# A change to a kernel

A Trainium2 kernel in raw Bass. Each change is traced through the code before it is run; then its result is given, and at the end why.

## The inputs

From the reference program:

~~~python
D_MODEL = 1024
BATCH = 1
SEQ = 256
DEPTH = 2
CHUNK = 64
Q_BLOCK = 128
N_A_LAYERS = DEPTH // 2
N_B_LAYERS = DEPTH - N_A_LAYERS
RWKV_HEAD = 64
RWKV_HEADS = D_MODEL // RWKV_HEAD
DECAY_LORA = 64
ICLR_LORA = 64
GATE_LORA = 160
LNX_EPS = 64e-5
MLA_HEADS = 16
QK_NOPE = 64
QK_ROPE = 32
V_HEAD = 64
Q_LORA = 384
KV_LORA = 256
ROPE_THETA = 10000.0
NEG_INF = -1e30
D_FF = 2816
CONV_W = 3
NORM_EPS = 1e-6
ROPE_THETA_2 = 500000.0
ROPE_FRACTION = 4
N_MIXERS = 2
DIFF_HEAD_DIM = 64
DIFF_HEADS = D_MODEL // (2 * DIFF_HEAD_DIM)
DIFF_V_DIM = 2 * DIFF_HEAD_DIM
DSA_HEAD_DIM = 64
DSA_HEADS = D_MODEL // DSA_HEAD_DIM
DSA_Q_RANK = D_MODEL // 4
IDX_HEADS = 8
IDX_DIM = 64
TOPK_MAX = 256
D_FF_2 = 4 * D_MODEL
N_DIFF_LAYERS = (DEPTH + 1) // 2
N_DSA_LAYERS = DEPTH // 2
_drawn_inputs = setup_inputs
def setup_inputs(seed=0):
    out = dict(first_inputs(seed))
    for name, value in second_inputs(seed + 1).items():
        if name != "x":
            out[name + "_2"] = value
    return out
def setup_inputs(seed=0):
    import zlib
    import numpy as np
    out = dict(_drawn_inputs(seed))
    spreads = {}
    factors = {'ffn_conv_b': 4.873,
     'a_w1': 6.473,
     'a_w2': 6.807,
     'norm_mix_2': 4.338,
     'norm_mlp_2': 3.507,
     'diff_q_norm_2': 8.0,
     'diff_k_norm_2': 8.0,
     'diff_lam_q1_2': 4.913,
     'diff_lam_k1_2': 8.0,
     'diff_subln_2': 5.899,
     'dsa_cq_norm_2': 7.153,
     'dsa_q_norm_2': 8.0,
     'dsa_k_norm_2': 8.0}
    for name, (base, spread) in spreads.items():
        noise = np.random.default_rng([zlib.crc32(name.encode()), seed]).standard_normal(out[name].shape)
        drawn = base * np.exp(spread * noise) if base else spread * noise
        out[name] = __import__('jax').numpy.asarray(drawn.astype(out[name].dtype))
    for name, factor in factors.items():
        out[name] = (out[name] * factor).astype(out[name].dtype)
    return out
~~~

## The kernel

This version passes the check below. Parts that the changes do not touch are left out, as marked.

~~~python
from contextlib import ExitStack
import math
import numpy as np
import concourse.bass as bass
from concourse import mybir
F32 = mybir.dt.float32
F32R = mybir.dt.float32r
I32 = mybir.dt.int32
ALU = mybir.AluOpType
ACT = mybir.ActivationFunctionType
AX_X = mybir.AxisListType.X
P = 128
T = 256
NT = T // P
D = 1024
# ... lines 16 to 22 left out
KV_LORA = 256
QK_ROPE = 32
# ... lines 25 to 58 left out
def program(nc, d, out_d):
# ... lines 60 to 63 left out
    with ctx:
# ... lines 65 to 72 left out
        def sem(name):
            return ctx.enter_context(nc.semaphore(name))
        ps = ctx.enter_context(nc.psum_tensor("ps", [P, 8, 512], F32))
# ... lines 76 to 99 left out
        def col(name, k):
            return cols[:, COL[name][0] + k:COL[name][0] + k + 1]
# ... lines 102 to 134 left out
        a_loaded = [sem("a_loaded0"), sem("a_loaded1")]
# ... lines 136 to 138 left out
        wm_rdy, sq_rdy = sem("wm_rdy"), sem("sq_rdy")
# ... lines 140 to 147 left out
        act_c = sem("act_c")
# ... lines 149 to 152 left out
        tp_rdy = sem("tp_rdy")
# ... lines 154 to 157 left out
        m_rdy = sem("m_rdy")
# ... lines 159 to 161 left out
        f1_rdy = sem("f1_rdy")
        gc_rdy = sem("gc_rdy")
        ge_rdy = sem("ge_rdy")
        h_rdy = sem("h_rdy")
# ... lines 166 to 171 stand in the diff
              ["ang", "cs",
               "sq", "rkp",
               "lc", "kkn",
# ... lines 175 to 189 left out
        uq = {n: sem("uq_" + n) for n in ["hi", "lo", "cl"]}
        hd_go = sem("hd_go")
        hd_rdy = sem("hd_rdy")
        pre = {n: sem("at_" + n) for n in
               ["tsm", "src",
# ... lines 195 to 199 left out
                "pt", "pte", "dq", "sm", "sme",
                "o", "ov",
                "dt", "dte", "sq7",
# ... lines 203 to 209 stand in the diff
        def kview(name, w):
            return d[name].rearrange("(k p) n -> p k n", p=P)
        def std(name, n0, n):
            v = kview(name, n)
            return [(0, 4, n, v[:, 0:4, n0:n0 + n]), (4 * n, 4, n, v[:, 4:8, n0:n0 + n])]
        A = []
        a_at = {}
# ... lines 217 to 225 left out
        a_at["ffn0"] = len(A)
        A += [None] * 11
        add("kvd", std("kv_w_down", 0, KV_LORA + QK_ROPE))
# ... lines 229 to 250 left out
        G0 = {"ffn0": 0, "ffn1": 11, "mlp0": 22, "mlp1": 30}
        NCH = {"ffn0": 11, "ffn1": 11, "mlp0": 8, "mlp1": 8}
# ... lines 253 to 272 left out
        def tbank(name, i):
            if name == "n0":
                return i
            return 4 + (i + {"n2": J["din"][0], "n3": J["sin"][0]}.get(name, 0)) % 4
        TI = {n: i for i, n in enumerate(["n0", "o0", "nf0", "n1", "o1", "nf1", "n2", "o2", "nm0",
                                          "n3", "o3", "nm1"])}
        LATE = {"n1": 1, "n2": 2, "n3": 3, "nm0": 0, "nm1": 0}
        XN = {n: i for i, n in enumerate([n for n in TI if n not in ("o1", "o3", *LATE)])}
        MI = {n: i for i, n in enumerate(["o0", "ffn0", "o1", "ffn1", "o2", "mlp0", "o3", "mlp1"])}
# ... lines 282 to 285 left out
        def x_at(mi, t, half=1):
# ... lines 287 to 412 left out
        def head_rows(i):
            return slice(CH * i, CH * i + CH)
# ... lines 415 to 442 left out
        h2h, h2l = over("h2h", "ringB", 4096, [P, KT, T]), over("h2l", "ringB", 6144, [P, KT, T])
        kvdh = over("kvdh", "arena", 0, [P, 2304])[:, :]
        qdh = over("qdh", "arena", 3072, [P, 3072])[:, :]
        kvuh = [over("kvuh%d" % k, "arena", a, [P, 2048])[:, :] for k, a in enumerate((18432, 14080))]
        quh = [over("quh%d" % k, "arena", a, [P, 2304])[:, :] for k, a in enumerate((3072, 16128))]
        ckvTh, ckvTl = (over("ckvTh", "arena", at_ckvT, [P, 2, T]),
# ... lines 449 to 454 stand in the diff
              (kvuh[1], kvuf[:, 2048:4096], kvul[:, 2048:4096]),
              (quh[0], ringA[:, a_qu[0], 0:2304], ringAl[:, a_qu[0], 0:2304]),
              (quh[1], ringA[:, a_qu[1], 0:2304], ringAl[:, a_qu[1], 0:2304])]
# ... lines 458 to 545 left out
        def _(sp):
# ... lines 547 to 553 left out
            def load_a(i):
# ... lines 555 to 557 left out
                for off, k, n, src in A[i]:
                    dst = ringA[:, i % 2, off:off + k * n].rearrange("p (k n) -> p k n", k=k)
                    sp.dma_start(dst, src).then_inc(a_loaded[i % 2], 16)
            def ffn_loads(w, gate_up):
                n = INST.index(w)
                a0, g0 = a_at[w], G0[w]
                def load_a(ch, par=None):
# ... lines 565 to 572 left out
                    if gate_up:
                        wi = d["ffn_w_in%d" % n].rearrange("(k p) m -> p k m", p=P)
                        for j in range(2):
                            sp.dma_start(dst[:, :, j, :], wi[:, :, bass.ds(ch * 256 + j * DFF, 256)]
                                         ).then_inc(a_loaded[ap], 16)
                    else:
                        wi = d["mlp_w1_%d" % (n - 2)].rearrange("(k p) m -> p k m", p=P)
                        dst = ringA[:, ap, :].rearrange("p (k n) -> p k n", k=KT)
                        for j in range(2):
                            sp.dma_start(dst[:, 4 * j:4 * j + 4, :],
                                         wi[:, 4 * j:4 * j + 4, bass.ds(ch * 512, 512)]
                                         ).then_inc(a_loaded[ap], 16)
                def step(ch, par):
                    bp = (g0 + par) % 2
                    if isinstance(ch, int) and ch < 2:
                        if ch == 0:
                            load_a(0)
                            load_a(1)
                            sp.wait_ge(m_rdy, 2 * MI[w])
# ... lines 592 to 636 left out
            sp.wait_ge(m_rdy, 2 * (MI["ffn0"] + 1))
# ... lines 638 to 655 left out
        def _(pe):
            mm = nc.tensor.matmul
            def wait_a(i):
                pe.wait_ge(a_loaded[i % 2], 32 * (i // 2 + 1))
            def turn_heads(name, half):
# ... lines 661 to 666 left out
                for t in range(NT):
                    for k in range(4 * half, 4 * half + 4):
# ... lines 669 to 671 left out
                        if t == 1 and k % 2:
                            last.then_inc(tp_rdy, 1)
            def turn16(name):
                for t in range(NT):
                    if name in XN:
                        pe.wait_ge(xn_rdy, 2 * XN[name] + t + 1)
                    for k in range(KT):
# ... lines 679 to 694 left out
                        if t == 1 and k % 2:
                            last.then_inc(tp_rdy, 1)
            def turn_tokens():
                rdy = 2 * XN["o0"]
                for c in range(NCK):
                    if c == NCK - 1:
                        keep(2, 0)
                    pe.wait_ge(*((wk["gx"], 1), (xn_rdy, rdy + 1), (wk["gx"], 2), (xn_rdy, rdy + 2))[c])
                    for p in range(KT):
# ... lines 704 to 709 left out
                        if c == NCK - 1 and p % 2:
                            last.then_inc(tp_rdy, 1)
# ... lines 712 to 717 left out
            def wait_hT(name):
                pe.wait_ge(hv_rdy, 4 * (TI[name] + 1))
                pe.wait_ge(ha_rdy, 4 * (TI[name] + 1))
# ... lines 721 to 738 left out
            def split_slot(a, banks, name=None, done=None, between=None, inside=None,
                           second_heads=None):
                n = A[a][0][2]
                for half in range(2):
                    ks = range(4 * half, 4 * half + 4)
                    pe.wait_ge(ah_rdy, 2 * SPLIT[a] + half + 1)
                    def product(t, left, right, start=False, stop=False, ready=None, ks=ks):
                        for k in ks:
                            if ready is not None and name and t == 0 and k % 2 == 0:
                                pe.wait_ge(ready, 4 * TI[name] + k // 2 + 1)
                            ins = mm(ps[:, banks[t], 0:n], left[:, k, t * P:(t + 1) * P],
                                     right[:, half, (k % 4) * n:(k % 4) * n + n],
                                     start=(start and k == 0), stop=(stop and k == KT - 1))
                        return ins
                    if done is m_rdy and half == 1:
                        pe.wait_ge(al_rdy, 2 * SPLIT[a] + half + 1)
                        for t in range(NT):
                            product(t, hTh, Ah)
                            product(t, hTl, Ah)
                            product(t, hTh, Al, stop=True).then_inc(m_rdy, 1)
# ... lines 759 to 788 left out
            def out_proj(n):
                a = a_at["wo%d" % n]
                mi = MI["o%d" % n]
                if mi:
                    pe.wait_ge(x_done, x_at(mi - 1, 1))
# ... lines 794 to 800 left out
            def ffn(w, nf):
                n = INST.index(w)
                g0 = G0[w]
                def first_of_all():
                    pe.wait_ge(ah_rdy, S0[w] + 1)
                    pe.wait_ge(al_rdy, S0[w] + 1)
                    for k in range(KT):
                        if k % 2 == 0:
                            pe.wait_ge(ha_rdy, 4 * TI[n_in] + k // 2 + 1)
# ... lines 810 to 813 left out
                    for k in range(KT):
                        if k % 2 == 0:
                            pe.wait_ge(hv_rdy, 4 * TI[n_in] + k // 2 + 1)
# ... lines 817 to 819 left out
                    last.then_inc(f1_rdy, 1)
                def first(ch, half, single=False):
# ... lines 822 to 842 left out
                    last.then_inc(f1_rdy, 1)
                def second_pair(ch):
                    parts = ((hidh, Bh), (hidh, Bl), (hidl, Bh))
                    def product(half, t, c_):
                        for i in range(3):
                            hb, wb = parts[i]
                            ins = mm(ps[:, 2 * t + c_, :], hb[:, half, t * P:t * P + P],
                                     wb[:, half, c_ * 512:c_ * 512 + 512],
                                     start=False, stop=(half == 1 and i == 2))
                        return ins
                    pe.wait_ge(bl_rdy, ch * 2 + (2 * g0 + 1))
                    pe.wait_ge(h_rdy, ch * 2 + (2 * g0 + 1))
                    product(0, 0, 0)
                    product(0, 0, 1)
                    product(0, 1, 0)
                    if w == "ffn1":
# ... lines 859 to 865 stand in the diff
                        product(0, 1, 1).then_inc(b_used, 1)
                    product(1, 1, 1).then_inc(m_rdy, 1)
                def second(ch, half, first_one=False, last_one=False):
                    pe.wait_ge(bl_rdy, ch * 2 + (2 * g0 + half + 1))
# ... lines 870 to 874 left out
                    for t in range(NT):
# ... lines 876 to 878 left out
                        for n, (f, i, c_) in enumerate(order):
# ... lines 880 to 886 left out
                            if last_one and t and nf == 2 and n == 5:
                                last.then_inc(half_rdy, 1)
                        if last_one:
                            last.then_inc(m_rdy, 1)
                    if not last_one:
                        last.then_inc(b_used, 1)
                n_in = {"ffn0": "nf0", "ffn1": "nf1", "mlp0": "nm0", "mlp1": "nm1"}[w]
                first_of_all()
                first(0, 1)
                second(0, 0, first_one=True)
                def step(ch, par):
                    if isinstance(ch, int) and ch == 0:
                        return
                    first(ch, 0)
                    second(ch + -1, 1)
                    first(ch, 1, single=isinstance(ch, int) and ch == NCH[w] - 1)
                    if nf == 1 and isinstance(ch, int) and ch == NCH[w] - 1:
# ... lines 904 to 1009 left out
            def key_part(s, q, part):
                w, v, rdy = ((kwh[:, s % 2, :], kxh, kp["wh"]), (kwl[s % 2][:, :], kxh, kp["wl"]),
                             (kwh[:, s % 2, :], kxl, None))[part]
                if rdy is not None:
                    pe.wait_ge(rdy, s + 1)
# ... lines 1015 to 1115 left out
            for u, name in ORDER:
# ... lines 1117 to 1210 left out
                elif (u, name) == (7, "h2"):
# ... lines 1212 to 1220 left out
            ffn("ffn0", 1)
# ... lines 1222 to 1229 left out
            def down(i, b0, w, hi, lo, hi_rdy, lo_rdy):
                n0 = 0 if i == 0 else 4 * TI["n1"]
                wh = MW[i][0].rearrange("p (k n) -> p k n", k=KT)
                wl = MW[i][2].rearrange("p (k n) -> p k n", k=KT)
                pe.wait_ge(*((dn["hi"], 1), (dn["hq"], 1))[i])
                rest, low = (hi, wl, None), (lo, wh, lo_rdy)
                parts = ((hi, wh, hi_rdy), rest, low) if i == 0 else ((hi, wh, hi_rdy), low, rest)
                for part in parts:
                    left, right, rdy = part
                    if rdy is None:
                        if i == 1:
                            small_turn(0, m_ckvn, 2, 1)
                        pe.wait_ge(dn["lo"], i + 1)
# ... lines 1243 to 1249 stand in the diff
                        if part is parts[2]:
                            last.then_inc(dn["pe"], 1)
            def up(j0, w, cols_, hi, lo, wh, wl, n):
                for left, right, rdy in ((hi, wh, None), (lo, wh, dn["tl"]), (hi, wl, dn["lo"])):
                    if rdy is not None:
                        pe.wait_ge(rdy, n[0] if rdy is dn["tl"] else n[1])
                    for j in range(4):
                        if rdy is None:
# ... lines 1258 to 1284 left out
            def attend(layer, qt, kt, v, dv, softs, values=None, behind_first=None,
                       tail=None):
                _, pr, pT = soft(softs)
                diff = layer == 1
                per = 2 if diff else 1
                u0, h0 = 16 * layer, [0, 16, 24][layer]
# ... lines 1291 to 1481 left out
            pe.wait_ge(uq["lo"], 2)
# ... lines 1483 to 1511 left out
        def _(act):
            chain = [0]
            A_ = nc.scalar.activation
            def link(ins):
                chain[0] += 1
                ins.then_inc(act_c, 1)
                act.wait_ge(act_c, chain[0])
# ... lines 1519 to 1554 left out
            def turned(name, gain, gain2=None):
                n = TI[name]
                for k in range(4, 8):
                    act.wait_ge(tp_rdy, 4 * n + k // 2 + 1)
                    src = ps[:, tbank(name, k // 2), (k % 2) * T:(k % 2) * T + T]
                    if gain2:
                        A_(hT2[:, k, :], src, ACT.Copy, scale=col(gain2, k))
                    if gain:
                        A_(hT[:, k, :], src, ACT.Copy, scale=col(gain, k)).then_inc(ha_rdy, 1)
                    else:
                        nc.scalar.copy(hT[:, k, :], src).then_inc(ha_rdy, 1)
            def head_root(name, i):
                root(name, st[:, 192 + 32 * i:224 + 32 * i], st[:, 128 + 32 * i:160 + 32 * i], HD, eps)
            def square(dst, src, at, ready=None):
                ins = A_(dst, src, ACT.Square, accum_out=hs[:, at:at + 1])
                if ready is None:
                    link(ins)
                else:
                    ins.then_inc(sq_rdy, 1)
                    act.wait_ge(sq_rdy, ready)
            def part_mean(dst, at):
                link(A_(hs[:, dst:dst + 1], hs[:, at:at + 1], ACT.Identity, bias=eps, scale=1.0 / D))
            def whole_root(dst, at, part):
# ... lines 1578 to 1593 stand in the diff
                def own(t):
                    act.wait_ge(m_rdy, 2 * mi + t + 1)
                    square(ps[:, 2 * t, :], ps[:, 2 * t + 1, :], 4 * t + 2, ready=2 * mi + t + 1)
                    whole_root(10 + t, 4 * t + 2, 4 * t + 1).then_inc(msd_rdy, 1)
                def summed(t, half):
                    o = slice(512 * half, 512 * half + 512)
                    act.wait_ge(x_done, x_at(mi, t, half))
                    square(xn[:, t, o], x[:, t, o], 8 + 4 * t + 2 * half)
                    if half:
                        whole_root(2 + t, 10 + 4 * t, 9 + 4 * t).then_inc(rms_rdy, 1)
                    else:
                        part_mean(9 + 4 * t, 8 + 4 * t)
                own(0)
                summed(0, 0)
                own(1)
                summed(0, 1)
                summed(1, 0)
                summed(1, 1)
# ... lines 1612 to 1616 left out
            def turned_split(name, gain=None, pairs_=range(4)):
                n = TI[name]
                for b in pairs_:
                    act.wait_ge(tp_rdy, 4 * n + b + 1)
                    if gain is None:
                        last = nc.scalar.copy(hTh[:, 2 * b:2 * b + 2, :].rearrange("p k t -> p (k t)"),
                                              ps[:, tbank(name, b), :])
                    for k in (2 * b, 2 * b + 1) if gain else ():
                        last = A_(hTh[:, k, :], ps[:, tbank(name, b), (k % 2) * T:(k % 2) * T + T],
                                  ACT.Copy, scale=gcol(gain, k))
                    last.then_inc(ha_rdy, 1)
            def round_slot(a, half):
                act.wait_ge(a_loaded[a % 2], 32 * (a // 2 + 1))
# ... lines 1630 to 1632 left out
                nc.scalar.copy(k_half(Ah[:, half, :], a, 0), k_half(ringA[:, a % 2, :], a, half)
                               ).then_inc(ah_rdy, 1)
            def round_a(w, ch, par, half):
                a0, g0 = a_at[w], G0[w]
                ap = (a0 + par) % 2
                act.wait_ge(a_loaded[ap], ch * 16 + (32 * ((a0 + par) // 2 + 1) - 16 * par))
                if not isinstance(ch, int) or ch >= 1:
                    act.wait_ge(f1_rdy, ch * 2 + (2 * g0 + half - 1))
                nc.scalar.copy(a_split(w, Ah, half), a_half(w, ap, half)).then_inc(ah_rdy, 1)
            def round_b(w, ch, par, half):
                g0 = G0[w]
                bp, n = (g0 + par) % 2, b_len(w)
                act.wait_ge(b_loaded[bp], ch * 16 + (32 * ((g0 + par) // 2 + 1) - 16 * par))
                if not isinstance(ch, int) or ch >= 1:
                    act.wait_ge(b_used, b_used_at(w, ch + -1, half))
                nc.scalar.copy(Bh[:, half, 0:n], ringB[:, bp, half * n:(half + 1) * n]
                               ).then_inc(bh_rdy, 1)
# ... lines 1650 to 1656 stand in the diff
                def step(ch, par):
                    last = isinstance(ch, int) and ch == NCH[w] - 1
                    for half in range(2):
                        n = ch * 2 + (2 * g0 + half + 1)
                        start = isinstance(ch, int) and ch + half == 0
                        end = last and half == 1
                        if end and then is not None:
                            round_slot(a_at[then], 0)
                        if not gelu or not (start or end):
                            act.wait_ge(f1_rdy, n)
                            if not start:
                                act.wait_ge(h_rdy, n - 1)
                            b, c0 = (0, 0) if start else (4 + 2 * half, T if end else 0)
                            nc.scalar.copy(gup if gelu else hsum, ps[:, b:b + 2, c0:c0 + T]
                                           ).then_inc(lo_rdy, 1)
                        if start and not gelu:
# ... lines 1673 to 1678 stand in the diff
                               ).then_inc(ge_rdy, 1)
                        if half == 0:
                            round_b(w, ch, par, 1)
                        elif not last:
                            round_b(w, ch + 1, 1 - par, 0)
                    if norm_name and isinstance(ch, int) and ch == 1:
                        late_norm(norm_name)
                    if then == "sin" and isinstance(ch, int) and ch == NCH[w] - 2:
                        act.wait_ge(uq_in, 16)
                        for k in range(2):
                            nc.scalar.copy(s_uqh[:, k, :], s_uq[:, k, :]).then_inc(uq["hi"], 1)
                chunk_walk(act, w, step)
# ... lines 1691 to 1704 left out
            def turned_keys(j):
                for s in range(4):
                    job(j + s, lambda p: nc.scalar.copy(
                        KT8[:, 2 * s:2 * s + 2, :].rearrange("p k t -> p (k t)"), p))
            def feature_copies(j, dst, parts):
                for s in parts:
                    o = dst[:, 512 * s:512 * s + 512]
                    job(j + s, lambda p, o=o: nc.scalar.copy(o, p))
            def v_copies(j, half):
                for t in range(NT):
                    o = vtok[:, t * D + half * 512:t * D + half * 512 + 512]
                    job(j + t, lambda p, o=o: nc.scalar.copy(o, p))
            def k_round(s):
# ... lines 1718 to 1720 left out
                nc.scalar.copy(by_k(kwh[:, s % 2, :]), k_unit(s)).then_inc(kp["wh"], 1)
# ... lines 1722 to 1726 left out
            for half in range(2):
# ... lines 1728 to 1730 left out
                nc.scalar.copy(kxh[:, o, :], fm(MIXES[3][1])[:, o, :]).then_inc(kp["xh"], 1)
# ... lines 1732 to 1764 left out
            def v_round(i, free=None, n=1):
                a = a_at["w_v"] + i // 2
                act.wait_ge(a_loaded[a % 2], 32 * (a // 2 + 1))
                if free is not None:
                    act.wait_ge(free, n)
                nc.scalar.copy(vwh[i][:, :], v_half(ringA, i)).then_inc(vp["wh"], 1)
# ... lines 1771 to 1799 left out
            nc.scalar.copy(vxh[:, :, :], fm(MIXES[5][1])).then_inc(vp["xh"], 1)
# ... lines 1801 to 1810 left out
            nc.scalar.copy(bsum, ps[:, bank(J["bonus"][0]), 0:CH]).then_inc(wk["bsc"], 1)
# ... lines 1812 to 1817 left out
            for m in range(2):
                for s in range(2):
                    o = btk[:, m, s * 512:(s + 1) * 512]
                    job(j, lambda p, o=o: nc.scalar.copy(o, p))
                    j += 1
            for m in range(2):
                act.wait_ge(wk["bt"], m + 1)
                nc.scalar.copy(btk_at(m, 2), ps[:, 2 + m, :]).then_inc(wk["btc"], 1)
# ... lines 1826 to 1830 left out
            for u, name in ORDER:
# ... lines 1832 to 1838 left out
                nc.scalar.copy(dst, ps[:, lane_bank(u, name), 0:256]).then_inc(wk["cpa"], 1)
# ... lines 1840 to 1853 left out
            for half in range(2):
                round_slot(a_at["wo0"] + 1, half)
            first_halves(0)
            ffn_start("ffn0", 0)
# ... lines 1858 to 1870 stand in the diff
                by_tile = lambda c: st[:, c:c + 16].rearrange("p (t h) -> p t h", t=NT)[:, :, o]
                A_(by_tile(40), by_tile(24), ACT.Sqrt, bias=eps, scale=0.5 / HD
                   ).then_inc(pre["osd"], 1)
            def attend(layer, softs):
                s_, pr, pT = soft(softs)
                diff = layer == 1
                per = 2 if diff else 1
                u0, h0 = 16 * layer, [0, 16, 24][layer]
                def turned_p(h):
                    act.wait_ge(pre["pt"], h0 + h + 1)
                    nc.scalar.copy(pT[:, (h0 + h) % 2, :], ps[:, turn_bank(h0, h, diff), 0:384]
# ... lines 1882 to 1889 left out
                for u in range(16):
                    if not diff and u in (3, 7):
                        round_slot(a_at["wo%d" % (layer + 1)], u // 4)
# ... lines 1893 to 1912 left out
                    link(A_(st[:, primed[0]:primed[0] + 1], eps, ACT.Sqrt))
                    primed[0] += 1
                    head_roots(0)
# ... lines 1916 to 1922 stand in the diff
                              ACT.Copy, scale=col("g_kv", k))
                last.then_inc(dn["h2"], 1)
            late_norm("n1")
            for b in range(4):
                act.wait_ge(dn["l2"], b + 1)
                for k in (2 * b, 2 * b + 1):
                    last = A_(hTh[:, k, :], ps[:, tbank("n1", b), (k % 2) * T:(k % 2) * T + T],
                              ACT.Copy, scale=col("g1_mix", k))
                last.then_inc(ha_rdy, 1)
            act.wait_ge(rs_rdy, LATE["n1"])
# ... lines 1933 to 1935 left out
            for k in range(2):
                round_m(2 + k, dn["kvu"], 32)
            root("ckv", st[:, 18:20], st[:, 16:18], KV_LORA, eps)
            def latent(n, b0, dst, gain, kts):
                act.wait_ge(dn["turn"], n)
                for k in range(kts):
                    last = A_(dst[:, k, :], ps[:, b0 + k // 2, (k % 2) * T:(k % 2) * T + T], ACT.Copy,
                              scale=col(gain, k))
# ... lines 1944 to 1948 left out
            round_m(4, a_loaded[a_qu[0]], 32 * (a_at["qu"] // 2 + 1))
            root("cq", st[:, 22:24], st[:, 20:22], Q_LORA, eps)
            j = J["kvu"][0]
            for q in range(4):
                if q == 2:
                    round_m(5, a_loaded[a_qu[1]], 32 * ((a_at["qu"] + 1) // 2 + 1))
                    latent(2, 2, cqTh, "q_n", 3)
                for t in range(NT):
                    def kpart(p):
                        return nc.scalar.copy(m_k[:, t, 4 * q:4 * q + 4, 0:64],
                                              p.rearrange("p (h n) -> p h n", h=4)[:, :, 0:64])
                    def vpart(p):
                        return nc.scalar.copy(
# ... lines 1962 to 2097 left out
        def _(pool):
            chain = [0]
            G = nc.gpsimd
            def link(ins):
                chain[0] += 1
                ins.then_inc(pool_c, 1)
                pool.wait_ge(pool_c, chain[0])
# ... lines 2105 to 2152 left out
            def group_norm(c):
# ... lines 2154 to 2156 left out
                G.tensor_tensor(groups(y), groups(y), bc(g, 2, 64), ALU.subtract).then_inc(wk["cen"], 1)
# ... lines 2158 to 2189 left out
            pool.wait_ge(a_loaded[a_qd], 32 * (a_at["qd"] // 2 + 1))
            pool.wait_ge(dn["hi"], 1)
            G.tensor_copy(MW[1][0], MW[1][1]).then_inc(dn["hq"], 1)
# ... lines 2193 to 2197 left out
            pool.wait_ge(a_loaded[a_at["wo2"] % 2], 32 * (a_at["wo2"] // 2 + 1))
# ... lines 2199 to 2219 left out
        def _(dve):
            chain = [0]
            V = nc.vector
            def link(ins):
                chain[0] += 1
                ins.then_inc(dve_c, 1)
                dve.wait_ge(dve_c, chain[0])
# ... lines 2227 to 2239 left out
            def turned(name, gain, gain2=None):
                n = TI[name]
                for k in range(4):
                    dve.wait_ge(tp_rdy, 4 * n + k // 2 + 1)
# ... lines 2244 to 2253 left out
            def rest_part(w, part):
                o = slice(4 * part, 4 * part + 4)
                dve.wait_ge(ah_rdy, S0[w] + 1)
                return V.tensor_tensor(a_split(w, Al, 0)[:, o], a_half(w, a_at[w] % 2, 0)[:, o],
                                       a_split(w, Ah, 0)[:, o].bitcast(F32), ALU.subtract)
            def first_halves(mi):
                dve.wait_ge(rows_in, 16)
                dve.wait_ge(*a_free[2 * SPLIT[a_at["wo%d" % (mi // 2)]] + 1])
                for t in range(NT):
                    V.tensor_tensor(xn[:, t, 0:512], ps[:, 2 * t, :],
                                    row(("g0_res", None, "g1_res")[mi])[:, 0:512], ALU.mult
                                    ).then_inc(wm_rdy, 1)
            def res_norm(mi, gain, following, w):
                lo, hi = slice(0, 512), slice(512, D)
                def weighted(t, o):
                    return V.tensor_tensor(xn[:, t, o], mview(t)[:, o], row(gain)[:, o], ALU.mult)
                def root(t):
                    dve.wait_ge(msd_rdy, 2 * mi + t + 1)
                    link(V.reciprocal(st[:, 12 + t:13 + t], st[:, 10 + t:11 + t]))
                def summed(t, o):
                    V.scalar_tensor_tensor(x[:, t, o], xn[:, t, o], st[:, 12 + t:13 + t], x[:, t, o],
                                           ALU.mult, ALU.add).then_inc(x_done, 1)
                dve.wait_ge(sq_rdy, 2 * mi + 1)
                link(weighted(0, hi))
                root(0)
                summed(0, lo)
                summed(0, hi)
                dve.wait_ge(sq_rdy, 2 * mi + 2)
                link(weighted(1, hi))
                root(1)
                summed(1, lo)
                norm(following, [0])
                summed(1, hi)
                dve.wait_ge(x_done, x_at(mi, 1))
# ... lines 2288 to 2290 left out
            def res_late(mi, gain):
                lo, hi = slice(0, 512), slice(512, D)
                def weighted(t, o):
                    return V.tensor_tensor(xn[:, t, o], mview(t)[:, o], row(gain)[:, o], ALU.mult)
                def root(t):
                    dve.wait_ge(msd_rdy, 2 * mi + t + 1)
                    link(V.reciprocal(st[:, 12 + t:13 + t], st[:, 10 + t:11 + t]))
                def summed(t, o):
# ... lines 2299 to 2315 stand in the diff
                dve.wait_ge(x_done, x_at(mi, 1))
            def res_plain(mi, name=None):
                if name:
                    late_scale(name)
                for t in range(NT):
                    if t == 0 or not name:
                        dve.wait_ge(m_rdy, 2 * mi + t + 1)
                    for o0, o1 in ((0, D),) if t == 0 else ((0, 512), (512, D)):
                        if t and name:
                            if o0:
                                dve.wait_ge(m_rdy, 2 * mi + 2)
                            else:
                                dve.wait_ge(half_rdy, {"nm0": 3, "nm1": 4}[name])
# ... lines 2329 to 2335 left out
                dve.wait_ge(x_done, x_at(mi, 1))
            def turned_split(name, gain=None):
                n = TI[name]
                for b in range(4):
                    dve.wait_ge(ha_rdy, 4 * n + b + 1)
                    if gain is None:
                        last = V.tensor_tensor(
                            hTl[:, 2 * b:2 * b + 2, :].rearrange("p k t -> p (k t)"),
                            ps[:, tbank(name, b), :],
                            hTh[:, 2 * b:2 * b + 2, :].rearrange("p k t -> p (k t)").bitcast(F32),
                            ALU.subtract)
                    for k in (2 * b, 2 * b + 1) if gain else ():
                        last = V.scalar_tensor_tensor(
                            hTl[:, k, :], ps[:, tbank(name, b), (k % 2) * T:(k % 2) * T + T],
                            gcol(gain, k), hTh[:, k, :].bitcast(F32), ALU.mult, ALU.subtract)
                    last.then_inc(hv_rdy, 1)
            def rest_slot(a, half):
                dve.wait_ge(ah_rdy, 2 * SPLIT[a] + half + 1)
                V.tensor_tensor(k_half(Al[:, half, :], a, 0), k_half(ringA[:, a % 2, :], a, half),
                                k_half(Ah[:, half, :], a, 0).bitcast(F32), ALU.subtract
                                ).then_inc(al_rdy, 1)
            def rest_a(w, ch, par, half):
                dve.wait_ge(ah_rdy, ch * 2 + (S0[w] + half + 1))
                V.tensor_tensor(a_split(w, Al, half), a_half(w, (a_at[w] + par) % 2, half),
                                a_split(w, Ah, half).bitcast(F32), ALU.subtract).then_inc(al_rdy, 1)
            def rest_b(w, ch, par, half):
                n = b_len(w)
                dve.wait_ge(bh_rdy, ch * 2 + (2 * G0[w] + half + 1))
                V.tensor_tensor(Bl[:, half, 0:n], ringB[:, (G0[w] + par) % 2, half * n:(half + 1) * n],
# ... lines 2365 to 2371 stand in the diff
                    rest_b(w, 0, 0, 0)
                def lo_at(ch, half):
                    return ch * 2 + (2 * g0 + half + 1 - {"ffn0": 1, "ffn1": 3}.get(w, 4))
# ... lines 2375 to 2380 left out
                def single_at(ch, half):
                    if isinstance(ch, int) and ch + half == 0:
                        return ps[:, 0:2, 0:T]
                    if isinstance(ch, int) and ch == NCH[w] - 1 and half:
                        return ps[:, 6:8, T:2 * T]
                    return None
                def conv(ch, half):
                    cw, cb = "conv_w%d" % layer, "conv_b%d" % layer
# ... lines 2389 to 2394 left out
                    else:
# ... lines 2396 to 2398 left out
                        else:
                            dve.wait_ge(f1_rdy, 2 * g0 + 1)
# ... lines 2401 to 2408 left out
                def step(ch, par):
                    last = isinstance(ch, int) and ch == NCH[w] - 1
                    for half in range(2):
                        if last and half and then is not None:
                            rest_slot(a_at[then], 0)
                        if layer is not None:
                            conv(ch, half)
                        start = isinstance(ch, int) and ch + half == 0
                        if not last and (layer is not None or not start):
# ... lines 2418 to 2423 stand in the diff
                            dve.wait_ge(h_rdy, n + -1)
                        if layer is None:
                            wid = 2 * T
# ... lines 2427 to 2432 left out
                        else:
# ... lines 2434 to 2436 left out
                            if direct is not None:
                                dve.wait_ge(f1_rdy, n)
# ... lines 2439 to 2445 left out
                        V.tensor_tensor(hidl[:, half, 0:wid], ht[:, 0:wid],
                                        hidh[:, half, 0:wid].bitcast(F32), ALU.subtract
                                        ).then_inc(h_rdy, 1)
                        if start and layer is None:
                            rest_b(w, 0, 0, 0)
                            rest_a(w, 1, 1, 0)
                        if then == "sin" and last:
                            dve.wait_ge(uq["hi"], half + 1)
                            V.tensor_tensor(s_uql[:, half, :], s_uq[:, half, :],
                                            s_uqh[:, half, :].bitcast(F32), ALU.subtract
                                            ).then_inc(uq["lo"], 1)
# ... lines 2457 to 2462 left out
            norm("n0")
            dve.wait_ge(cols_in, 16)
            turned("n0", "g0_mix")
# ... lines 2466 to 2489 left out
            for half in range(2):
                o = slice(4 * half, 4 * half + 4)
                dve.wait_ge(kp["xh"], half + 1)
                V.tensor_tensor(kxl[:, o, :], fm(MIXES[3][1])[:, o, :], kxh[:, o, :].bitcast(F32),
                                ALU.subtract).then_inc(kp["xl"], 1)
# ... lines 2495 to 2612 left out
            def v_rest(i):
                dve.wait_ge(vp["wh"], i + 1)
                V.tensor_tensor(v_half(ringAl, i), v_half(ringA, i), vwh[i][:, :].bitcast(F32),
                                ALU.subtract).then_inc(vp["wl"], 1)
# ... lines 2617 to 2650 left out
            for u, name in ORDER:
# ... lines 2652 to 2670 left out
                else:
                    dst = {"h1": "ua", "h2": "ub", "h3": "u1"}[name]
# ... lines 2673 to 2684 left out
                elif (u, name) == (7, "h2"):
# ... lines 2686 to 2689 left out
            for l in range(2):
                o, g = slice(256 * l, 256 * l + 256), gn_sums(3)[:, 4 * l:4 * l + 4]
# ... lines 2692 to 2694 left out
                link(V.tensor_tensor(groups(y3[:, o]), groups(y3[:, o]), bc(g, 2, 64), ALU.subtract))
# ... lines 2696 to 2709 left out
            rest_slot(a_at["wo0"] + 1, 0)
            first_halves(0)
            rest_slot(a_at["wo0"] + 1, 1)
# ... lines 2713 to 2725 stand in the diff
                dve.wait_ge(pre["osd"], half + 2)
                link(V.reciprocal(by_tile(24), by_tile(40)))
                V.tensor_scalar(by_tile(24), by_tile(24), 1.0 - LAM_INIT, None, ALU.mult
# ... lines 2729 to 2734 left out
            def attend(layer, dv, softs, scale, add):
                s_, pr, _ = soft(softs)
                diff = layer == 1
                u0, h0 = 16 * layer, [0, 16, 24][layer]
# ... lines 2739 to 2760 left out
                for u in range(16):
# ... lines 2762 to 2765 left out
                    for i, (lo, hi) in enumerate(((0, P), (P, 384))):
                        ins = V.tensor_tensor_reduce(
                            s1[:, lo:hi], ps[:, 2 + (u0 + u) % 4, lo:hi], add[:, lo:hi],
# ... lines 2769 to 2806 left out
            def rotate(x1, x2, turns, tmp, done=None):
# ... lines 2808 to 2812 left out
                V.tensor_tensor(x1, tmp[0], tmp[1], ALU.subtract)
                ins = V.tensor_tensor(x2, tmp[2], tmp[3], ALU.add)
                if done is not None:
                    ins.then_inc(done, 1)
                else:
                    link(ins)
# ... lines 2819 to 2826 stand in the diff
                        col("g_kv", k), h2h[:, k, :].bitcast(F32), ALU.mult, ALU.subtract)
                last.then_inc(dn["l2"], 1)
            late_scale("n1")
            turned_split("n1", "g1_mix")
            rest_m(1)
            dve.wait_ge(dn["out"], 2)
            rms_tiles("ckv", m_down[:, :, 0:KV_LORA], KV_LORA, 16, m_ckvn).then_inc(pre["tsm"], 1)
            rest_m(2)
            def latent(n, b0, hi, lo, gain, kts):
                dve.wait_ge(dn["th"], n)
                for k in range(kts):
                    last = V.scalar_tensor_tensor(
                        lo[:, k, :], ps[:, b0 + k // 2, (k % 2) * T:(k % 2) * T + T], col(gain, k),
                        hi[:, k, :].bitcast(F32), ALU.mult, ALU.subtract)
                last.then_inc(dn["tl"], 1)
            latent(1, 0, ckvTh, ckvTl, "kv_a", 2)
            rest_m(3)
# ... lines 2844 to 2852 left out
            rest_m(4)
            latent(2, 2, cqTh, cqTl, "q_n", 3)
            rest_m(5)
# ... lines 2856 to 2861 left out
            for q in range(4):
                if q % 2 == 0:
                    heads_out(2 * q, m_KT, 4 * q)
                for t in range(NT):
                    dve.wait_ge(job_out, J["qu"][0] + 2 * q + t + 1)
                    c1, s1 = bc(cos1[:, t, :], 1, 4), bc(sin1[:, t, :], 1, 4)
                    hs = slice(4 * q, 4 * q + 4)
# ... lines 2869 to 3127 left out
~~~

## The check

Each version is built for the chip and then run in the instruction-level simulator with its race detector on. The run must end, and the outputs must be finite and agree with the reference within bounds. A version can fail by a data race, a semaphore race, a deadlock, NaN or inf, wrong values, a read of memory that it has not written, or a refusal by the build. The simulator fills memory that was never written with NaN and refuses most reads of bytes that still belong to an earlier tile. The race detector takes semaphore waits and drains, with what follows from them, as order. Queue order serves between TensorE's matmuls and transposes, except in the row-tile case below; on another engine it does not order a compute instruction's write after an earlier compute instruction's read, whatever the distance. It also counts as data races, when nothing orders them, two engines on one PSUM bank and 32-partition quadrant, reads included; two matmuls from different row tiles of one tiling mode into one bank and quadrant; and two Pool instructions in which different Q7 cores both read or both write the same 16 partitions, the cores being counted from each operand's start partition. A wait on an engine's compute instruction covers its earlier compute instructions. Most reads of SBUF or PSUM bytes last written under another tensor's name are refused, padding included.

## Change 1, to the kernel above

~~~diff
--- before.py
+++ after.py
@@ -166,6 +166,7 @@
         hs_rdy = sem("hs_rdy")
         gate_rdy = sem("gate_rdy")
         half_rdy = sem("half_rdy")
+        quart_rdy = sem("quart_rdy")
         lo_rdy = sem("lo_rdy")
         xs_rdy = sem("xs_rdy")
         wk = {n: sem("wk_" + n) for n in
@@ -203,7 +204,7 @@
                 "ix", "ixr", "ixs"]}
         dn = {n: sem("dn_" + n) for n in
               ["hi", "hq", "lo",
-               "h2", "l2",
+               "he", "h2", "h2v", "l2",
                "pe", "out",
                "turn", "th", "tl", "kt", "kto", "qto",
                "kvu", "rope"]}
@@ -449,6 +450,7 @@
                         over("ckvTl", "arena", at_ckvn, [P, 2, T]))
         cqTh, cqTl = (over("cqTh", "arena", at_cqT, [P, 3, T]), over("cqTl", "arena", at_cqn, [P, 3, T]))
         a_kvd, a_qd, a_qu = a_at["kvd"] % 2, a_at["qd"] % 2, [(a_at["qu"] + s) % 2 for s in range(2)]
+        KVD_EARLY = 7 * (KV_LORA + QK_ROPE)
         MW = [(kvdh, ringA[:, a_kvd, 0:2304], ringAl[:, a_kvd, 0:2304]),
               (qdh, ringA[:, a_qd, 0:3072], ringAl[:, a_qd, 0:3072]),
               (kvuh[0], kvuf[:, 0:2048], kvul[:, 0:2048]),
@@ -859,7 +861,7 @@
                         product(0, 1, 1).then_inc(b_used, 1)
                     pe.wait_ge(bl_rdy, ch * 2 + (2 * g0 + 2))
                     pe.wait_ge(h_rdy, ch * 2 + (2 * g0 + 2))
-                    product(1, 0, 0)
+                    product(1, 0, 0).then_inc(quart_rdy, 1)
                     product(1, 0, 1).then_inc(m_rdy, 1)
                     product(1, 1, 0).then_inc(half_rdy, 1)
                     if w == "ffn0":
@@ -1243,7 +1245,10 @@
                     for t in range(NT):
                         for k in range(KT):
                             if rdy is not None and t == 0 and k % 2 == 0:
-                                pe.wait_ge(rdy, n0 + k // 2 + 1)
+                                if rdy is dn["h2"]:
+                                    pe.wait_ge((dn["h2"], dn["h2v"])[k // 2 % 2], k // 4 + 1)
+                                else:
+                                    pe.wait_ge(rdy, n0 + k // 2 + 1)
                             last = mm(ps[:, b0 + t, 0:w], left[:, k, t * P:(t + 1) * P], right[:, k, :],
                                       start=(right is wh and left is hi and k == 0),
                                       stop=(part is parts[2] and k == KT - 1))
@@ -1578,16 +1583,18 @@
                 return A_(st[:, dst:dst + 1], hs[:, at:at + 1], ACT.Sqrt, bias=hs[:, part:part + 1],
                           scale=1.0 / D)
             def res_late_root(mi):
-                for t, first, out in ((0, 1, 4), (1, 3, 0)):
+                for t in range(NT):
+                    act.wait_ge((quart_rdy, half_rdy)[t], mi // 2 + 1)
+                    if t:
+                        act.wait_ge(wm_rdy, 3 * (mi // 2 + 1))
+                    square(ps[:, (4, 0)[t], :], ps[:, 2 * t, :], 4 * t)
+                    part_mean(4 * t + 1, 4 * t)
                     act.wait_ge(m_rdy, 2 * mi + t + 1)
-                    square(ps[:, out, :], ps[:, first, :], 4 * t, ready=2 * mi + t + 1)
-                    part_mean(4 * t + 1, 4 * t)
-                    act.wait_ge(wm_rdy, 2 * mi + t + 1)
-                    square(ps[:, first - 1, :], ps[:, first - 1, :], 4 * t + 2)
+                    square(ps[:, (5, 0)[t], :], ps[:, 2 * t + 1, :], 4 * t + 2, ready=2 * mi + t + 1)
                     whole_root(10 + t, 4 * t + 2, 4 * t + 1).then_inc(msd_rdy, 1)
             def first_halves(mi):
                 for t in range(NT):
-                    act.wait_ge(wm_rdy, 2 * mi + t + 1)
+                    act.wait_ge(wm_rdy, mi + mi // 2 + t + 1)
                     square(ps[:, 2 * t, :], ps[:, 2 * t, :], 4 * t)
                     part_mean(4 * t + 1, 4 * t)
             def res_norm(mi):
@@ -1650,7 +1657,7 @@
             def ffn_start(w, half):
                 act.wait_ge(*a_free[S0[w] + half - 2])
                 round_a(w, 0, 0, half)
-            def ffn(w, gelu, then=None, norm_name=None):
+            def ffn(w, gelu, then=None, norm_name=None, early=None):
                 g0 = G0[w]
                 if gelu:
                     round_b(w, 0, 0, 0)
@@ -1673,6 +1680,8 @@
                             round_b(w, 0, 0, 0)
                         if not last:
                             round_a(w, ch + 1, 1 - par, half)
+                        if end and early is not None:
+                            early()
                         if gelu:
                             act.wait_ge(gc_rdy, n)
                             A_(ge[:, half, :], gc[:, half, :], ACT.Gelu_apprx_tanh
@@ -1858,13 +1867,18 @@
             res_norm(0)
             turned_split("nf0", "g0_ffn")
             ffn_start("ffn0", 1)
-            ffn("ffn0", True)
+            def round_kvd_first():
+                act.wait_ge(f1_rdy, 2 * (G0["ffn0"] + NCH["ffn0"]) - 1)
+                act.wait_ge(a_loaded[a_kvd], 32 * (a_at["kvd"] // 2 + 1))
+                nc.scalar.copy(MW[0][0][:, 0:KVD_EARLY], MW[0][1][:, 0:KVD_EARLY]
+                               ).then_inc(dn["he"], 1)
+            ffn("ffn0", True, early=round_kvd_first)
             prime(ACT.Sqrt)
             def round_m(i, rdy, n):
                 act.wait_ge(rdy, n)
                 nc.scalar.copy(MW[i][0], MW[i][1]).then_inc(dn["hi"], 1)
             act.wait_ge(f1_rdy, 2 * (G0["ffn0"] + NCH["ffn0"]))
-            round_m(0, a_loaded[a_kvd], 32 * (a_at["kvd"] // 2 + 1))
+            nc.scalar.copy(MW[0][0][:, KVD_EARLY:], MW[0][1][:, KVD_EARLY:]).then_inc(dn["hi"], 1)
             res_late_root(1)
             def head_roots(half):
                 o = slice(4 * half, 4 * half + 4)
@@ -1916,7 +1930,7 @@
                 turned_p(16 // per - 1)
                 if diff:
                     link(squares(5))
-            for b in range(4):
+            for b in (0, 2):
                 act.wait_ge(tp_rdy, 4 * TI["n1"] + b + 1)
                 for k in (2 * b, 2 * b + 1):
                     last = A_(h2h[:, k, :], ps[:, tbank("n1", b), (k % 2) * T:(k % 2) * T + T],
@@ -2299,17 +2313,17 @@
                     V.scalar_tensor_tensor(x[:, t, o], xn[:, t, o], st[:, 12 + t:13 + t], x[:, t, o],
                                            ALU.mult, ALU.add).then_inc(x_done, 1)
                 dve.wait_ge(rows_in, 16)
+                dve.wait_ge(quart_rdy, mi // 2 + 1)
+                weighted(0, lo).then_inc(wm_rdy, 1)
                 dve.wait_ge(m_rdy, 2 * mi + 1)
-                weighted(0, lo).then_inc(wm_rdy, 1)
-                dve.wait_ge(sq_rdy, 2 * mi + 1)
                 weighted(0, hi)
                 dve.wait_ge(half_rdy, mi // 2 + 1)
-                weighted(1, lo).then_inc(wm_rdy, 1)
+                link(weighted(1, lo))
                 root(0)
                 summed(0, lo)
-                dve.wait_ge(sq_rdy, 2 * mi + 2)
+                summed(0, hi)
+                dve.wait_ge(m_rdy, 2 * mi + 2)
                 link(weighted(1, hi))
-                summed(0, hi)
                 root(1)
                 summed(1, lo)
                 summed(1, hi)
@@ -2365,7 +2379,7 @@
                                 Bh[:, half, 0:n].bitcast(F32), ALU.subtract).then_inc(bl_rdy, 1)
             def ffn_start(w, half):
                 rest_a(w, 0, 0, half)
-            def ffn(w, layer=None, then=None):
+            def ffn(w, layer=None, then=None, early=None):
                 g0 = G0[w]
                 F = DFF // P
                 if layer is not None:
@@ -2418,6 +2432,8 @@
                             rest_a(w, ch + 1, 1 - par, half)
                         n = ch * 2 + (2 * g0 + half + 1)
                         m = ch * 4 + (4 * g0 + 2 * half + 1)
+                        if last and half and early is not None:
+                            early()
                         if layer is not None:
                             dve.wait_ge(ge_rdy, n)
                         if not isinstance(ch, int) or n >= 2:
@@ -2713,13 +2729,20 @@
             res_norm(0, "g0_res", "nf0", "ffn0")
             turned_split("nf0", "g0_ffn")
             ffn_start("ffn0", 1)
-            ffn("ffn0", 0)
+            def rest_kvd(k0, k1):
+                o = slice(k0 * 288, k1 * 288)
+                return V.tensor_tensor(MW[0][2][:, o], MW[0][1][:, o], MW[0][0][:, o].bitcast(F32),
+                                       ALU.subtract)
+            def rest_kvd_first():
+                dve.wait_ge(dn["he"], 1)
+                rest_kvd(0, 3)
+            ffn("ffn0", 0, early=rest_kvd_first)
+            rest_kvd(3, 7)
             def rest_m(i):
                 dve.wait_ge(*((dn["hi"], 1), (dn["hq"], 1), *((dn["hi"], j) for j in (2, 3, 4, 5)))[i])
                 V.tensor_tensor(MW[i][2], MW[i][1], MW[i][0].bitcast(F32), ALU.subtract
                                 ).then_inc(dn["lo"], 1)
             res_late(1, "g0_fres")
-            rest_m(0)
             def head_scales(half):
                 o = slice(4 * half, 4 * half + 4)
                 by_tile = lambda c: st[:, c:c + 16].rearrange("p (t h) -> p t h", t=NT)[:, :, o]
@@ -2819,8 +2842,17 @@
             def quarters(buf, h, n):
                 return [buf[:, i * h * n:(i + 1) * h * n].rearrange("p (h n) -> p h n", h=h)
                         for i in range(4)]
+            for b in (1, 3):
+                dve.wait_ge(tp_rdy, 4 * TI["n1"] + b + 1)
+                for k in (2 * b, 2 * b + 1):
+                    last = V.tensor_scalar(
+                        h2h[:, k, :], ps[:, tbank("n1", b), (k % 2) * T:(k % 2) * T + T],
+                        col("g_kv", k), None, ALU.mult)
+                last.then_inc(dn["h2v"], 1)
+            dve.wait_ge(dn["hi"], 1)
+            rest_kvd(7, 8).then_inc(dn["lo"], 1)
             for b in range(4):
-                dve.wait_ge(dn["h2"], b + 1)
+                dve.wait_ge((dn["h2"], dn["h2v"])[b % 2], b // 2 + 1)
                 for k in (2 * b, 2 * b + 1):
                     last = V.scalar_tensor_tensor(
                         h2l[:, k, :], ps[:, tbank("n1", b), (k % 2) * T:(k % 2) * T + T],
~~~

### Trace

**Step 1. Hunks in order.**
- New semaphore `quart_rdy`.
- `dn` gains "he" and "h2v".
- `KVD_EARLY = 7 * 288 = 2016` columns out of the 2304 in `MW[0]`.
- `second_pair`: `product(1, 0, 0)` increments `quart_rdy`.
- PE `down`: the wait on `dn["h2"]` alternates between "h2" and "h2v".
- ACT `res_late_root`: new order and waits over banks 0 to 5. `first_halves` gets new `wm_rdy` thresholds.
- ACT `ffn` gains `early`; `round_kvd_first` rounds 7/8 of the kvd weights, and the remainder follows after the ffn.
- ACT writes `h2h` only for b = 0, 2.
- DVE `res_late`: one `wm_rdy` increment instead of two, and both `sq_rdy` waits removed.
- DVE `ffn` gains `early`. `rest_kvd` covers units 0-3, 3-7 and 7-8, and `rest_m(0)` is gone.
- DVE writes `h2h` for b = 1, 3 and increments "h2v"; the l2 loop alternates its wait.

**Step 2. Do the `wm_rdy` counts add up?** `first_halves(0)` adds 2, giving 2. `res_late(1)` now adds 1, giving 3. `first_halves(2)` adds 2, giving 5. `res_late(3)` gives 6. ACT waits `mi + mi // 2 + t + 1`: 1, 2 for mi = 0 and 4, 5 for mi = 2. `res_late_root` waits `3 * (mi // 2 + 1)`: 3 for mi = 1 and 6 for mi = 3. All match.

**Step 3. `quart_rdy` counts.** `second_pair` increments it once per call. The threshold `mi // 2 + 1` is 1 for mi = 1 and 2 for mi = 3, the same formula and the same function as `half_rdy`. Both thresholds can be reached, one per ffn of that kind. At that increment the three parts of half 0 and the three of half 1 for t = 0, c_ = 0 have all been issued into bank 0. TensorE matmuls complete in program order, so bank 0 is final.

**Step 4. ACT writes to bank 4, then 5.** `square(ps[:, (4, 0)[t], :], ps[:, 2 * t, :], 4 * t)` writes bank 4 at t = 0. Could the last `first` product or its reader still use bank 4? PE passed `pe.wait_ge(h_rdy, ch * 2 + (2 * g0 + 2))` before `product(1, 0, 0)`, and DVE raises `h_rdy` at the end of a half. The hidden readers come before that increment on DVE, and its completion covers earlier ones. At t = 1 the output is bank 0, which DVE read in `weighted(0, lo)`; `act.wait_ge(wm_rdy, 3)` closes that overwrite.

**Step 5. Who reads bank 0 after `quart_rdy`?** ACT, t = 0:
`act.wait_ge((quart_rdy, half_rdy)[t], mi // 2 + 1)`, then the square with input `ps[:, 0, :]`.
DVE: `dve.wait_ge(rows_in, 16)`, `dve.wait_ge(quart_rdy, mi // 2 + 1)`, then `weighted(0, lo).then_inc(wm_rdy, 1)`, which reads `mview(0)[:, 0:512]`.

The definition of `mview` is left out. Its place is fixed by its uses: `first_halves` forms the same product `xn[:, t, 0:512]` from `ps[:, 2 * t, :]`, and `weighted(t, hi)` supplies the other 512 columns of the matrix product that PE leaves in `ps[:, 2 * t + c_, :]`. So `mview(0)[:, lo]` is bank 0, all 128 partitions.

Does any wait order these two reads? ACT before it has `round_m`'s replacement copy and `act.wait_ge(f1_rdy, 22)`. Neither depends on DVE's `weighted`. The first ACT wait on `wm_rdy` with value 3 stands inside `if t:`, so it comes after the t = 0 square. In the other direction, DVE before `weighted(0, lo)` waits for `he`, `rows_in` and `quart_rdy`, none of which follows the square. Both engines are released by the same PE increment.

**Step 6. How did the old code keep them apart?** ACT squared bank 1 first and raised `sq_rdy`. DVE meanwhile read bank 0, raised `wm_rdy`, and waited `sq_rdy` before `weighted(0, hi)` on bank 1. ACT waited `wm_rdy` before bank 0. The new version drops both halves of that exchange.

**Step 7. The remaining banks of the same routine.** Bank 1: after `m_rdy` 3, ACT runs `square(ps[:, 5, :], ps[:, 1, :], ...)` and DVE runs `weighted(0, hi)`, with no `sq_rdy` wait between. Bank 2: after `half_rdy` 1, ACT additionally waits `wm_rdy` 3, but that covers only `weighted(0, lo)`; `link(weighted(1, lo))` on bank 2 is later and increments `dve_c`. Bank 3: both go after `m_rdy` 4. DVE's `root(0)` waits `msd_rdy` 3, which orders ACT's t = 0 work before it, not the t = 1 squares. Four unordered pairs stand.

**Step 8. Is a pair of reads a fault?** The check counts two engines on one bank and 32-partition quadrant, reads included. The Trainium skill's PSUM page agrees for the chip: a ScalarE read with a VectorE read on one bank and quadrant raises `PSUM_COLLISION`, and colliding readers mostly get wrong data. So this is a fault.

**Step 9. kvd weights.** ACT "he" is raised after columns 0:2016. DVE `rest_kvd(0, 3)` and `(3, 7)` cover columns 0:864 and 864:2016, behind `dve.wait_ge(dn["he"], 1)`. Columns 2016:2304 follow `dn["hi"]` 1, and `dn["lo"]` rises once there, then by `rest_m(1)`, as before. PE waits `dn["hi"]` 1 for every column of `wh`; ACT's "hi" copy completes after the "he" copy. What last used arena 0 and the `ringAl` slot, and when SP loads kvd, is in left-out lines, so those two stay open.

**Step 10. Could `early` hang?** ACT runs it after `f1_rdy` 21 and before the `gc_rdy` wait of the last half; the printed part of PE's last-half product needs nothing from it. DVE waits `he` before `ge_rdy`. ACT's `he` copy needs the kvd load, whose gate is unseen. No printed cycle appears.

**Step 11. h2h split.** n1 turns lie in banks 4 to 7. ACT takes b = 0, 2 (banks 4, 6); DVE takes 5, 7. DVE's l2 pass waits h2 1, h2v 1, h2 2, h2v 2 for b = 0 to 3, so bank 4 and bank 6 are read after ACT is done. ACT's later reads wait `dn["l2"], b + 1`. PE's index is `k // 2 % 2` and `k // 4 + 1`: k = 0, 2, 4, 6 give h2 1, h2v 1, h2 2, h2v 2. `V.tensor_scalar` reading PSUM and writing SBUF is legal. This part closes.

**Step 12. Weighing.** The bank 0 pair in `res_late_root(1)` against `res_late(1)` exists on every schedule, because no semaphore separates the two, and it comes first. The values themselves would probably agree in the simulator, so the race detector is what should stop it. The forecast is a data race: an ACT and a DVE read of PSUM bank 0 after `quart_rdy`.

Verdict before the run: it fails with a data race (chance of passing: 5 in 100).

### Result

The version failed with a data race.

~~~text
PsumBankConflict: PSUM bank conflict (core 0): Activation READ(ps) and the earlier DVE READ(ps) both use PSUM bank 0, partitions 0-31, and nothing orders them: the earlier instruction is DVE instruction #491 and engine Activation is only synchronized with DVE instructions through #489.
Prior Instruction I-10587 : DVE TensorTensor wait:S[quart_rdy]>=1 out=[dt.float32@xn_54_set:[[2048, 128], [1, 512]]] in=[dt.float32@ps_set:[[4096, 128], [1, 512]], dt.float32@rows_56_set+1024:[[6656, 128], [1, 512]]] op=AluOpType.mult  update:S[wm_rdy]++1
Current Instruction I-8183 : ACT Activation wait:S[quart_rdy]>=1 out=[dt.float32@ps_set+2048:[[4096, 128], [1, 512]], dt.float32@hs_63_set:[[16, 128], [1, 1]]] in=[dt.float32@ps_set:[[4096, 128], [1, 512]], 0, 1, 0] func=ActivationFunctionType.Square  update:S[act_c]++1
~~~

## Trying a fix

Steps 5 to 7 found this. DVE #491 is `weighted(0, lo)` and the later instruction is ACT's bank 0 square; both wait `quart_rdy` 1, and ACT knows DVE only through #489. Banks 1, 2 and 3 need ordering too, so the alternating `wm_rdy`/`sq_rdy` exchange returns, with `quart_rdy` still opening it.

~~~diff
--- before.py
+++ after.py
@@ -1586,6 +1586,5 @@
                 for t in range(NT):
                     act.wait_ge((quart_rdy, half_rdy)[t], mi // 2 + 1)
-                    if t:
-                        act.wait_ge(wm_rdy, 3 * (mi // 2 + 1))
+                    act.wait_ge(wm_rdy, 2 * mi + t + 1)
                     square(ps[:, (4, 0)[t], :], ps[:, 2 * t, :], 4 * t)
                     part_mean(4 * t + 1, 4 * t)
@@ -1595,5 +1594,5 @@
             def first_halves(mi):
                 for t in range(NT):
-                    act.wait_ge(wm_rdy, mi + mi // 2 + t + 1)
+                    act.wait_ge(wm_rdy, 2 * mi + t + 1)
                     square(ps[:, 2 * t, :], ps[:, 2 * t, :], 4 * t)
                     part_mean(4 * t + 1, 4 * t)
@@ -2316,12 +2315,12 @@
                 dve.wait_ge(quart_rdy, mi // 2 + 1)
                 weighted(0, lo).then_inc(wm_rdy, 1)
-                dve.wait_ge(m_rdy, 2 * mi + 1)
+                dve.wait_ge(sq_rdy, 2 * mi + 1)
                 weighted(0, hi)
                 dve.wait_ge(half_rdy, mi // 2 + 1)
-                link(weighted(1, lo))
+                weighted(1, lo).then_inc(wm_rdy, 1)
                 root(0)
                 summed(0, lo)
                 summed(0, hi)
-                dve.wait_ge(m_rdy, 2 * mi + 2)
+                dve.wait_ge(sq_rdy, 2 * mi + 2)
                 link(weighted(1, hi))
                 root(1)
~~~

DVE reads banks 0 and 2 first and ACT follows on `wm_rdy`; ACT reads banks 1 and 3 first and DVE follows on `sq_rdy`. `wm_rdy` totals become 2, 4, 6 and 8, matching `2 * mi + t + 1` at every user. The waits form no cycle, since each engine's increment precedes the wait that answers it. The remaining risk is a second fault behind this one: the early kvd rounding writes the arena and `ringAl`, whose last users are left out. A pass is more likely than not. Chance of passing: 77 in 100.

The patched version passed the check.

The pass confirms the exchange and the `wm_rdy` totals; the patched version was not run on a chip. The patch cures the fault: `wm_rdy` and `sq_rdy` order all four banks. It gives up the unordered reads of one bank by both engines, on each of the four banks, and DVE's first read still starts on `quart_rdy`. ACT's waits on `quart_rdy` and `half_rdy` are now implied by `wm_rdy`. The early kvd rounding passed with the rest, untested alone; the forecast says its last users are left out.

## Why change 1 failed

The deciding rule is the check's: two engines on one PSUM bank and 32-partition quadrant conflict, reads included. Before the change, the alternating waits on `wm_rdy` and `sq_rdy` kept ACT and DVE on different banks.

A chip would be at risk too. The Trainium skill's PSUM page reports that overlapping ScalarE and VectorE reads of one bank and quadrant raise `PSUM_COLLISION` and mostly return wrong data. A chip run of this kernel: not run.

The trace in hindsight. The forecast was right, by the right cause; step 5 decided it, and steps 6 and 7 named the lost exchange and the other banks.

The message confirms step 5's inference about the unprinted `mview`: DVE's input starts at `ps` offset 0. The pairs of step 7 on banks 1, 2 and 3 also recount as unordered, but the message names bank 0 alone. The patched version has none of the four.

Step 4 rested on unprinted DVE readers, and step 9 left the reuse of arena and `ringAl` and the kvd load open. The kvd and `h2h` changes, and the new square output in bank 5, remain in the patched version, so the check found no fault in them there. Step 12's guess that the values would agree was not tested in the failing version, since that run stopped at the conflict.

To carry over. When a change gives two engines an earlier start on the same PSUM results, list each bank and 32-partition quadrant that both read, and see that semaphore waits, directly or through what follows from them, order the two reads. One producer semaphore that releases both engines does not order their reads against each other. In particular, see what a removed wait in a bank-swapping handshake kept apart.
